# A change to a kernel

A Trainium2 kernel in raw Bass. Each change is traced through the code before it is run; then its result is given, and at the end why.

## The inputs

From the reference program:

~~~python
D_MODEL = 1024
BATCH = 1
SEQ = 256
DEPTH = 1
EPS = 1e-6
ROPE_THETA = 10000.0
Q_BLOCK = 128
A_HEADS = 8
A_HEAD_DIM = 64
A_WIDTH = A_HEADS * A_HEAD_DIM
MOBA_BLOCK = 256
MOBA_TOPK = 3
B_HEADS = 8
B_NOPE = 64
B_ROPE = 32
B_QK = B_NOPE + B_ROPE
B_V = 64
B_Q_RANK = 384
B_KV_RANK = 256
B_WIDTH = B_HEADS * B_V
D_FF = 4 * D_MODEL
IN_SPLITS = (A_WIDTH, A_WIDTH, A_WIDTH, B_Q_RANK, B_KV_RANK, B_ROPE, D_MODEL, D_MODEL)
IN_WIDTH = sum(IN_SPLITS)
kernel_name = "hybrid_gated_moba_mla_block"
_drawn_inputs = setup_inputs
def setup_inputs(seed: int = 0) -> dict:
    key = jax.random.key(seed)
    ks = jax.random.split(key, 15)
    def dense(k, fan_in, shape):
        return jax.random.normal(k, shape, jnp.float32) * fan_in ** -0.5
    def gain(k, shape):
        return 1.0 + 0.02 * jax.random.normal(k, shape, jnp.float32)
    return {
        "x": jax.random.normal(ks[0], (BATCH, SEQ, D_MODEL), jnp.float32),
        "g_mix": gain(ks[1], (DEPTH, D_MODEL)),
        "w_in": dense(ks[2], D_MODEL, (DEPTH, D_MODEL, IN_WIDTH)),
        "b_gate": 0.02 * jax.random.normal(ks[3], (DEPTH, 2, D_MODEL), jnp.float32),
        "g_cq": gain(ks[4], (DEPTH, B_Q_RANK)),
        "w_q_up": dense(ks[5], B_Q_RANK, (DEPTH, B_Q_RANK, B_HEADS * B_QK)),
        "g_ckv": gain(ks[6], (DEPTH, B_KV_RANK)),
        "w_kv_up": dense(ks[7], B_KV_RANK, (DEPTH, B_KV_RANK, B_HEADS * (B_NOPE + B_V))),
        "w_o_a": dense(ks[8], A_WIDTH, (DEPTH, A_WIDTH, D_MODEL)),
        "w_o_b": dense(ks[9], B_WIDTH, (DEPTH, B_WIDTH, D_MODEL)),
        "w_out": dense(ks[10], D_MODEL, (DEPTH, D_MODEL, D_MODEL)),
        "g_mlp": gain(ks[11], (DEPTH, D_MODEL)),
        "w_ff1": dense(ks[12], D_MODEL, (DEPTH, D_MODEL, D_FF)),
        "w_ff2": dense(ks[13], D_FF, (DEPTH, D_FF, D_MODEL)),
        "g_final": gain(ks[14], (D_MODEL,)),
    }
def setup_inputs(seed=0):
    import zlib
    import numpy as np
    out = dict(_drawn_inputs(seed))
    spreads = {}
    factors = {'g_mix': 8.0, 'b_gate': 8.0, 'g_cq': 8.0, 'g_ckv': 8.0, 'g_mlp': 9.054, 'g_final': 8.278}
    for name, (base, spread) in spreads.items():
        noise = np.random.default_rng([zlib.crc32(name.encode()), seed]).standard_normal(out[name].shape)
        drawn = base * np.exp(spread * noise) if base else spread * noise
        out[name] = jnp.asarray(drawn.astype(out[name].dtype))
    for name, factor in factors.items():
        out[name] = (out[name] * factor).astype(out[name].dtype)
    return out
~~~

## The kernel

This version passes the check below. Parts that the changes do not touch are left out, as marked.

~~~python
from contextlib import ExitStack
import numpy as np
import concourse.bass as bass
from concourse import mybir
F32 = mybir.dt.float32
F32R = mybir.dt.float32r
BF16 = mybir.dt.bfloat16
ALU = mybir.AluOpType
ACT = mybir.ActivationFunctionType
AX_X = mybir.AxisListType.X
P = 128
SEQ, D = 256, 1024
TT = SEQ // P
KT = D // P
A_HEADS, A_DIM = 8, 64
A_WIDTH = A_HEADS * A_DIM
B_HEADS, B_NOPE, B_ROPE, B_V = 8, 64, 32, 64
B_QK = B_NOPE + B_ROPE
Q_RANK, KV_RANK = 384, 256
D_FF = 4 * D
EPS = 1e-6
ROPE_THETA = 10000.0
SCALE_A = float(A_DIM) ** -0.5
SCALE_B = float(B_QK) ** -0.5
MASKED = -3.0e38
HALF = 512
COL_QA, COL_KA, COL_VA = 0, A_WIDTH, 2 * A_WIDTH
COL_CQ = 3 * A_WIDTH
COL_CKV = COL_CQ + Q_RANK
CKV_W = KV_RANK + B_ROPE
COL_GATE = COL_CKV + CKV_W
CQ, CKV, KA, QA, VA, QB0, QB1, KVB0, KVB1, GATE0 = range(10)
NGATE = 2 * D // HALF
CHUNKS = GATE0 + NGATE
SHAPE = {CQ: (Q_RANK, KT), CKV: (CKV_W, KT), KA: (HALF, KT), QA: (HALF, KT), VA: (HALF, KT),
         QB0: (4 * B_QK, 3), QB1: (4 * B_QK, 3), KVB0: (HALF, 2), KVB1: (HALF, 2)}
SHAPE.update({GATE0 + n: (HALF, KT) for n in range(NGATE)})
SLOTS = 4
SLOT_W = 2048
UNITS_OF = {}
# ... lines 41 to 45 left out
U_GATE = UNITS_OF[GATE0][0]
U_WO = _u
U_OUT = U_WO + 4
U_FF = U_OUT + 4
FF_CHUNKS = D_FF // HALF
UNITS = U_FF + 4 * FF_CHUNKS
AHEAD = SLOTS - 1
GROUPS = [(path, t, range(h, h + (4 >> t))) for path in range(2) for t in range(TT)
          for h in range(0, 8, 4 >> t)]
NG = len(GROUPS)
G_SLOT = 1
STEPS = 4 * NGATE
S_BANK = 4
S_HALF = HALF // 2
O_GROUP = [max(g for g in range(NG) if GROUPS[g][:2] == (path, t)) for path in range(2) for t in range(TT)]
O_STEP = [g + G_SLOT + 2 for g in O_GROUP]
O_BANK = 7
QK_BANK = (7, 4, 5, 6)
Y_BANK = (2, 0, 2, 0)
WARM_UP = 36
ROW_BANK = (2, 3, 0, 1)
def rope_tables(dim):
    half = dim // 2
    inv = np.power(np.float32(ROPE_THETA), -np.arange(half, dtype=np.float32) / np.float32(half))
    ang = np.arange(SEQ, dtype=np.float32)[:, None] * inv.astype(np.float32)[None, :]
    cos, sin = np.cos(ang).astype(np.float32), np.sin(ang).astype(np.float32)
    c = np.concatenate([cos, cos], axis=1).reshape(TT, P, dim).transpose(1, 0, 2)
    s = np.concatenate([-sin, sin], axis=1).reshape(TT, P, dim).transpose(1, 0, 2)
    return np.ascontiguousarray(np.stack([c, s], axis=1))
def hybrid_block(nc, x, g_mix, w_in, b_gate, g_cq, w_q_up, g_ckv, w_kv_up, w_o_a, w_o_b, w_out,
# ... lines 76 to 84 left out
    with ExitStack() as ctx:
        def sb(name, shape, dt):
            return ctx.enter_context(nc.sbuf_tensor(name, shape, dt))
        def sem(name):
            return ctx.enter_context(nc.semaphore(name))
# ... lines 90 to 102 left out
        rows = sb("rows", [P, 4, HALF], F32)
        prob = sb("prob", [P, 4, HALF], F32)
        k_rope = sb("k_rope", [P, TT, B_ROPE], F32)
        k_tmp = sb("k_tmp", [P, 2, B_ROPE], F32)
# ... lines 107 to 115 left out
        rstd = sb("rstd", [P, 16], F32)
        negmax = sb("negmax", [P, NG, 4], F32)
        rowsum = sb("rowsum", [P, 4, 8], F32)
        rrow = sb("rrow", [P, 4, 8], F32)
        ps = ctx.enter_context(nc.psum_tensor("ps", [P, 8, HALF], F32))
        N_MIX, N_CQ, N_CKV, N_MLP, N_FIN = 0, 2, 4, 6, 8
        R_QA, R_QB = 10, 12
        SSQ_MLP, SSQ_FIN = 6, 10
# ... lines 124 to 133 left out
        tab_landed = sem("tab_landed")
        bias_landed = sem("bias_landed")
        grow_landed = sem("grow_landed")
        first_landed = sem("first_landed")
# ... lines 138 to 162 left out
        qkT_ready = sem("qkT_ready")
        scored = sem("scored")
        max_ready = sem("max_ready")
        p_ready = sem("p_ready")
        p_turned = sem("p_turned")
        pT_ready = sem("pT_ready")
        pv_done = sem("pv_done")
        rrow_ready = sem("rrow_ready")
        p_scaled = sem("p_scaled")
# ... lines 172 to 199 left out
        ACT_READ = {CQ: (lat_rows, 2), CKV: (lat_rows, 4), VA: (act_read, 2), QB0: (rows_act, 2),
                    QB1: (rows_act, 4), KVB0: (rows_act, 6), KVB1: (rows_act, 8)}
        DVE_READ = {CKV: (krope_done, 2), KA: (rows_dve, 2), QA: (rows_dve, 4), QB0: (rows_dve, 6),
                    QB1: (rows_dve, 8)}
        DVE_READ.update({GATE0 + q: (gate_lin, TT * (q + 1)) for q in range(NGATE)})
        def used(u):
            for c in range(CHUNKS):
                first, n, _ = UNITS_OF[c]
                if first <= u < first + n:
                    if u < first + n - 1:
                        return chunk_half, 1 + sum(UNITS_OF[b][1] == 2 for b in range(c))
                    return chunk_done, TT * (c + 1)
            if u < U_OUT:
                return y_done, 4 + u - U_WO + 1
            if u < U_FF:
                return mix_done, 3 + (u - U_OUT) // 2
            return (u_done, 2) if u < U_FF + 2 else (w2_used, u - U_FF - 1)
        def bcast(ap, n):
            return ap.unsqueeze(1).broadcast_to([P, n, ap.shape[-1]])
# ... lines 219 to 235 left out
        def unit_width(u):
            if u >= U_FF:
                return SLOT_W
            s = unit_source(u).shape
            return s[1] * s[2]
        block = ctx.enter_context(nc.Block())
        @block.sync
        def _(sp):
            def load_unit(u):
                s, src = u % SLOTS, unit_source(u)
                dst = raw[:, s, 0:unit_width(u)].rearrange("p (k n) -> p k n", k=src.shape[1])
                if u >= SLOTS:
                    sp.wait_ge(wlo_ready, 2 * (u - SLOTS) + 2)
                if u == 0:
                    half = src.shape[1] // 2
                    sp.dma_start(dst[:, 0:half, :], src[:, 0:half, :]).then_inc(first_landed, 16)
                    dst, src = dst[:, half:, :], src[:, half:, :]
                sp.dma_start(dst, src).then_inc(raw_landed[s], 16)
            def load_ff(c, j):
                s = (U_FF + j) % SLOTS
                sp.wait_ge(wlo_ready, (c * 8) + 2 * (U_FF + j - SLOTS) + 2)
                if j < 2:
                    src = w1_v[:, :, bass.ds(c * HALF + j * 256, 256)]
                    dst = raw[:, s, :].rearrange("p (k n) -> p k n", k=KT)
                else:
                    src = w_ff2[0, bass.ds(c * HALF + (j - 2) * 256, 256), :].rearrange(
                        "(f p) n -> p f n", p=P)
                    dst = raw[:, s, :].rearrange("p (k n) -> p k n", k=2)
                sp.dma_start(dst, src).then_inc(raw_landed[s], 16)
# ... lines 265 to 279 left out
        def _(pool):
# ... lines 281 to 297 left out
            def inverse_root(src, dst, w, width, rest=EPS):
                pool.tensor_scalar(var[:, dst:dst + w], src, 1.0 / width, rest, ALU.mult,
                                   ALU.add).then_inc(var_done, 1)
                n_var[0] += 1
                pool.wait_ge(var_done, n_var[0])
                pool.tensor_tensor(rstd[:, dst:dst + w], var[:, dst:dst + w], neg_half[:, 0:w],
                                   ALU.pow).then_inc(rstd_done, 1)
                n_rstd[0] += 1
                pool.wait_ge(rstd_done, n_rstd[0])
            def scaled(src, dst, factor):
                pool.tensor_scalar(rstd[:, dst:dst + TT], rstd[:, src:src + TT], factor, None,
                                   ALU.mult).then_inc(rstd_done, 1)
                n_rstd[0] += 1
# ... lines 311 to 320 left out
            for t in range(TT):
                pool.dma_start(gates[:, t, :], b_row.partition_broadcast(P)).then_inc(bias_landed, 16)
            pool.wait_ge(scored, NG // 2)
            pool.dma_start(g_mlp_row, g_mlp[0].partition_broadcast(P)).then_inc(grow_landed, 16)
            pool.dma_start(g_fin_row, g_final.partition_broadcast(P)).then_inc(grow_landed, 16)
# ... lines 326 to 334 left out
        RSTD_MIX, RSTD_QA, RSTD_CQ, RSTD_QB, RSTD_CKV, RSTD_MLP, RSTD_FIN = 1, 2, 3, 4, 5, 6, 8
        @block.scalar
        def _(act):
            def copy(dst, src, scale=1.0):
                return nc.scalar.activation(dst, src, ACT.Copy, scale=scale)
            def high(u, h):
                s, w = u % SLOTS, unit_width(u) // 2
                if u == 0:
                    act.wait_ge((first_landed, raw_landed[0])[h], 16)
                elif h == 0:
                    act.wait_ge(raw_landed[s], 16 * (u // SLOTS + 1))
                    if u >= SLOTS:
                        act.wait_ge(*used(u - SLOTS))
                copy(whi[:, s, h * w:(h + 1) * w], raw[:, s, h * w:(h + 1) * w]).then_inc(whi_ready, 1)
            def high_unit(u):
                high(u, 0)
                high(u, 1)
            def squares(src, n, col, junk):
                nc.scalar.activation(junk, src, ACT.Square, accum_out=ssq[:, col:col + 1]).then_inc(ssq_done, 1)
            def chunk(c, t):
                act.wait_ge(chunk_done, TT * c + t + 1)
                return ps[:, 2 * (c % 2) + t, 0:SHAPE[c][0]]
            def qkT_copy(e):
                act.wait_ge(qk_turned, e + 1)
                bank = QK_BANK[e % 4]
                src = ps[:, bank, :].rearrange("p (b s) -> p b s", b=4)
                if e < 4:
                    which, t = 1 - e // 2, e % 2
                    copy(qkT_a[:, which, :, t * P:(t + 1) * P], src).then_inc(qkT_ready, 1)
                else:
                    which, c, t = (e - 4) // 4, (e - 4) % 4 // 2, e % 2
                    copy(qkT_b[0:B_QK, which, 4 * c:4 * c + 4, t * P:(t + 1) * P],
                         src[0:B_QK, :, :]).then_inc(qkT_ready, 1)
            def up_rows(c, t):
# ... lines 369 to 371 left out
                if c >= KVB0:
# ... lines 373 to 375 left out
                    h = 4 * (c - KVB0)
                    copy(v_b[:, t, h * B_V:(h + 4) * B_V].rearrange("p (h n) -> p h n", h=4),
                         src[:, :, B_NOPE:B_NOPE + B_V], r)
                else:
                    act.wait_ge(qk_turned, 2 * (c - QB0) + t + 1)
                    act.wait_ge(rstd_done, RSTD_QB)
                    r = rstd[:, R_QB + t:R_QB + t + 1]
                copy(dst[:, :, 0:B_NOPE], src[:, :, 0:B_NOPE], r).then_inc(rows_act, 1)
            def up_both(c):
                up_rows(c, 0)
                up_rows(c, 1)
# ... lines 387 to 393 left out
            for k in range(KT):
                if k % 2 == 0:
                    act.wait_ge(x_turned, k // 2 + 1)
                copy(xT_hi[:, k, :], ps[:, 4 + k // 2, (k % 2) * SEQ:(k % 2 + 1) * SEQ],
                     gcol[:, k:k + 1]).then_inc(xT_hi_done, 1)
                if k in (1, 3):
# ... lines 400 to 407 left out
            for t in range(TT):
                copy(cq_rows[:, t, :], chunk(CQ, t), rstd[:, N_MIX + t:N_MIX + t + 1]).then_inc(lat_rows, 1)
            act.wait_ge(lat_rows, 2)
            for t in range(TT):
                squares(cq_rows[:, t, :], Q_RANK, N_CQ + t, prob[:, 2 + t, 0:Q_RANK])
            high_unit(5)
            high_unit(6)
            for t in range(TT):
                copy(ckv_rows[:, t, :], chunk(CKV, t)[:, 0:KV_RANK],
                     rstd[:, N_MIX + t:N_MIX + t + 1]).then_inc(lat_rows, 1)
            act.wait_ge(lat_rows, 4)
            for t in range(TT):
                squares(ckv_rows[:, t, :], KV_RANK, N_CKV + t, prob[:, 2 + t, 0:KV_RANK])
            high_unit(7)
            act.wait_ge(gcol_landed, 32)
            for k in range(5):
                if k % 2 == 0:
                    act.wait_ge(latT, k // 2 + 1)
                copy(lat_hi[:, k, :], ps[:, 4 + k // 2, (k % 2) * SEQ:(k % 2 + 1) * SEQ],
                     gcol[:, KT + k:KT + k + 1]).then_inc(latT_hi, 1)
            high_unit(8)
            high_unit(9)
            high_unit(10)
            qkT_copy(0)
            qkT_copy(1)
            high_unit(11)
            high_unit(12)
            qkT_copy(2)
            qkT_copy(3)
            for t in range(TT):
                copy(v_a[:, t, :], chunk(VA, t), rstd[:, N_MIX + t:N_MIX + t + 1]).then_inc(act_read, 1)
            high_unit(13)
            up_both(QB0)
            high_unit(14)
            up_both(QB1)
            high_unit(15)
            qkT_copy(4)
            qkT_copy(5)
            up_both(KVB0)
            high_unit(16)
            qkT_copy(6)
            qkT_copy(7)
            def exps(g):
                path, t, heads = GROUPS[g]
                keys = P * (t + 1)
                act.wait_ge(max_ready, g + 1)
                if g >= 2:
                    act.wait_ge(p_turned, g - 1)
                for i, h in enumerate(heads):
                    col = g % 2 * S_HALF + i // 2 * keys
                    e = nc.scalar.activation(prob[:, g % 2, i * keys:(i + 1) * keys],
                                             ps[:, S_BANK + i % 2, col:col + keys], ACT.Exp,
                                             bias=negmax[:, g, i:i + 1],
                                             accum_out=rowsum[:, 2 * path + t, h:h + 1])
                e.then_inc(p_ready, 1)
            def tanh_rows(q):
                for t in range(TT):
                    act.wait_ge(gate_lin, TT * q + t + 1)
                    nc.scalar.activation(gates[:, t, q * HALF:(q + 1) * HALF],
                                         gates[:, t, q * HALF:(q + 1) * HALF], ACT.Tanh,
                                         scale=0.5).then_inc(gate_done, 1)
            def oT_high(j):
                path, t = divmod(j, 2)
                act.wait_ge(pv_done, O_GROUP[j] + 1)
                copy(oT_hi[:, path, :, t * P:(t + 1) * P],
                     ps[:, O_BANK, :].rearrange("p (b s) -> p b s", b=4)).then_inc(oT_hi_done, 1)
            for s in range(STEPS):
                if s == 0:
                    up_both(KVB1)
                if s < 2:
                    qkT_copy(8 + 2 * s)
                    qkT_copy(9 + 2 * s)
                if s in O_STEP:
                    oT_high(O_STEP.index(s))
                if 0 <= s - G_SLOT < NG:
                    exps(s - G_SLOT)
                high(U_GATE + AHEAD + s // 2, s % 2)
                if s % 4 == 3 and s > 3:
                    tanh_rows(s // 4 - 1)
            tanh_rows(NGATE - 1)
            def turned_high(j, done, ready, t, half, scale=1.0):
                act.wait_ge(done, j + 1)
                copy(xT_hi[:, 4 * half:4 * half + 4, t * P:(t + 1) * P],
                     ps[:, 4 + j, :].rearrange("p (b s) -> p b s", b=4), scale).then_inc(ready, 1)
            high_unit(25)
            turned_high(0, m_turned, mT_hi, 0, 0, 0.5)
            turned_high(1, m_turned, mT_hi, 0, 1, 0.5)
            high_unit(26)
            high_unit(27)
            turned_high(2, m_turned, mT_hi, 1, 0, 0.5)
            high_unit(28)
            high_unit(29)
            turned_high(3, m_turned, mT_hi, 1, 1, 0.5)
            def res_squares(i, done, col):
                act.wait_ge(done, i + 1)
                t, n = divmod(i, 2)
                squares(xs[:, t, n * HALF:(n + 1) * HALF], HALF, col + i, prob[:, i, :])
            res_squares(0, res_done, SSQ_MLP)
            res_squares(1, res_done, SSQ_MLP)
            high(30, 0)
            turned_high(0, h_turned, hT_hi, 0, 0)
            turned_high(1, h_turned, hT_hi, 0, 1)
            high(30, 1)
            high(31, 0)
            res_squares(2, res_done, SSQ_MLP)
            high(31, 1)
            res_squares(3, res_done, SSQ_MLP)
            high_unit(32)
            turned_high(2, h_turned, hT_hi, 1, 0)
            turned_high(3, h_turned, hT_hi, 1, 1)
            def high_ff(c, j, h):
                s = (U_FF + j) % SLOTS
                if h == 0:
                    act.wait_ge(raw_landed[s], c * 16 + 16 * ((U_FF + j) // SLOTS + 1))
                    if j == 3:
                        act.wait_ge(w2_used, c * 2)
                    elif j < 6:
                        act.wait_ge(u_done, c * 2 + j - 3)
                    else:
                        act.wait_ge(w2_used, c * 2 + 1)
                w = SLOT_W // 2
                copy(whi[:, s, h * w:(h + 1) * w], raw[:, s, h * w:(h + 1) * w]).then_inc(whi_ready, 1)
            def relu(c, p):
                act.wait_ge(u_done, c * 2 + p + 1)
                nc.scalar.activation(prob[:, p, :], ps[:, 4 + p, :], ACT.Relu).then_inc(u_relu, 1)
            def u_high(c, p):
                act.wait_ge(u_sq, c * 2 + p + 1)
                copy(lat_hi[:, 2 * p:2 * p + 2, :].rearrange("p a b -> p (a b)"), prob[:, 2 + p, :])\
                    .then_inc(uT_hi_done, 1)
            def mlp_chunk(c, last=False):
# ... lines 538 to 549 left out
            for t in range(TT):
                relu(0, t)
                high(U_FF + 3 + t, 0)
                act.wait_ge(u_turned, t + 1)
                copy(lat_hi[:, 0:4, t * P:(t + 1) * P], ps[:, 6 + t, :].rearrange("p (b s) -> p b s", b=4))\
                    .then_inc(uT_hi_done, 1)
                high(U_FF + 3 + t, 1)
# ... lines 557 to 561 left out
            def final_half(t):
                act.wait_ge(fin_scaled, 2 * t + 2)
                act.wait_ge(rstd_done, RSTD_FIN + t)
                copy(final_rows[:, t, HALF:D], final_rows[:, t, HALF:D],
                     rstd[:, N_FIN + t:N_FIN + t + 1]).then_inc(fin_rows_act, 1)
            for i in range(2 * TT):
# ... lines 568 to 572 left out
            act.dma_start(out_v[:, 1, HALF:D], final_rows[:, 1, HALF:D]).then_inc(out_stored_act, 16)
        @block.vector
        def _(dve):
            def low(u, h):
                s, w = u % SLOTS, unit_width(u) // 2
                dve.wait_ge(whi_ready, 2 * u + h + 1)
                nc.vector.tensor_tensor(wlo[:, s, h * w:(h + 1) * w], raw[:, s, h * w:(h + 1) * w],
                                        whi[:, s, h * w:(h + 1) * w].bitcast(F32),
                                        ALU.subtract).then_inc(wlo_ready, 1)
            def low_unit(u):
                low(u, 0)
                low(u, 1)
            def chunk(c, t):
                dve.wait_ge(chunk_done, TT * c + t + 1)
                return ps[:, 2 * (c % 2) + t, 0:SHAPE[c][0]]
            n_rot = [0]
            def rotate(src, dst, tab, t, r, heads, dim, tmp_a, tmp_b, done, before):
                if before:
                    dve.wait_ge(done, before)
                half = dim // 2
                shape = dict(h=heads)
                a = tmp_a.rearrange("p (h n) -> p h n", **shape)
                b = tmp_b.rearrange("p (h n) -> p h n", **shape)
                cos, sin = bcast(tab[:, 0, t, :], heads), bcast(tab[:, 1, t, :], heads)
                nc.vector.scalar_tensor_tensor(out=a, in0=src, scalar=r, in1=cos, op0=ALU.mult, op1=ALU.mult)
                nc.vector.scalar_tensor_tensor(out=b[:, :, 0:half], in0=src[:, :, half:dim], scalar=r,
                                               in1=sin[:, :, 0:half], op0=ALU.mult, op1=ALU.mult)
                nc.vector.scalar_tensor_tensor(out=b[:, :, half:dim], in0=src[:, :, 0:half], scalar=r,
                                               in1=sin[:, :, half:dim], op0=ALU.mult,
                                               op1=ALU.mult).then_inc(rope_part, 1)
                n_rot[0] += 1
                dve.wait_ge(rope_part, n_rot[0])
                nc.vector.tensor_tensor(dst, a, b, ALU.add).then_inc(done, 1)
            def rotate_a(c):
                for t in range(TT):
                    src = chunk(c, t).rearrange("p (h n) -> p h n", h=A_HEADS)
                    col = (N_MIX if c == KA else R_QA) + t
                    slot = 2 * (c - KA) + t
                    rotate(src, rows[:, slot, :].rearrange("p (h n) -> p h n", h=A_HEADS), tab_a, t,
                           rstd[:, col:col + 1], A_HEADS, A_DIM, prob[:, 0, :],
                           prob[:, 1, :], rows_dve, slot)
            def rotate_qb(c):
                for t in range(TT):
                    src = chunk(c, t).rearrange("p (h n) -> p h n", h=4)[:, :, B_NOPE:B_QK]
                    slot = 2 * (c - QB0) + t
                    dve.wait_ge(rows_act, slot + 1)
                    dst = rows[:, slot, 0:4 * B_QK].rearrange("p (h n) -> p h n", h=4)[:, :, B_NOPE:B_QK]
                    rotate(src, dst, tab_b, t, rstd[:, R_QB + t:R_QB + t + 1], 4, B_ROPE,
                           prob[:, 0, 0:4 * B_ROPE], prob[:, 1, 0:4 * B_ROPE], rows_dve, 4 + slot)
            def spread_kb(c):
                for t in range(TT):
                    slot = 2 * (c - KVB0) + t
                    dve.wait_ge(qk_turned, 4 + slot + 1)
                    dst = rows[:, slot, 0:4 * B_QK].rearrange("p (h n) -> p h n", h=4)[:, :, B_NOPE:B_QK]
                    nc.vector.tensor_copy(dst, bcast(k_rope[:, t, :], 4)).then_inc(rows_dve, 1)
            dve.wait_ge(gmix_landed, 16)
            for k in range(KT):
                dve.wait_ge(xT_hi_done, k // 2 * 2 + 2)
                nc.vector.scalar_tensor_tensor(out=xT_lo[:, k, :],
                                               in0=ps[:, 4 + k // 2, (k % 2) * SEQ:(k % 2 + 1) * SEQ],
                                               scalar=gcol[:, k:k + 1], in1=xT_hi[:, k, :].bitcast(F32),
                                               op0=ALU.mult, op1=ALU.subtract).then_inc(xT_lo_done, 1)
                if k in (1, 3):
                    low(0, k // 2)
            for u in range(1, 7):
                low_unit(u)
            dve.wait_ge(tab_landed, 32)
            dve.wait_ge(rstd_done, RSTD_MIX)
            for t in range(TT):
                dve.wait_ge(lat_rows, 3 + t)
                rotate(chunk(CKV, t)[:, KV_RANK:CKV_W].rearrange("p (h n) -> p h n", h=1),
                       k_rope[:, t:t + 1, :], tab_b, t, rstd[:, N_MIX + t:N_MIX + t + 1], 1, B_ROPE,
                       k_tmp[:, 0, :], k_tmp[:, 1, :], krope_done, t)
            low_unit(7)
            dve.wait_ge(gcol_landed, 32)
            for k in range(5):
                dve.wait_ge(latT_hi, min(k // 2 * 2 + 2, 5))
                nc.vector.scalar_tensor_tensor(out=lat_lo[:, k, :],
                                               in0=ps[:, 4 + k // 2, (k % 2) * SEQ:(k % 2 + 1) * SEQ],
                                               scalar=gcol[:, KT + k:KT + k + 1],
                                               in1=lat_hi[:, k, :].bitcast(F32),
                                               op0=ALU.mult, op1=ALU.subtract).then_inc(latT_lo, 1)
            low_unit(8)
            rotate_a(KA)
            low_unit(9)
            low_unit(10)
            dve.wait_ge(rstd_done, RSTD_QA)
            rotate_a(QA)
            low_unit(11)
            low_unit(12)
            low_unit(13)
            dve.wait_ge(rstd_done, RSTD_QB)
            rotate_qb(QB0)
            low_unit(14)
            rotate_qb(QB1)
            low_unit(15)
            dve.wait_ge(krope_done, 2)
            spread_kb(KVB0)
            low_unit(16)
            def row_max(g):
                path, t, heads = GROUPS[g]
                dve.wait_ge(scored, g // 2 + 1)
                cols = slice(g % 2 * S_HALF, (g % 2 + 1) * S_HALF)
                nc.vector.tensor_reduce(negmax[:, g, 0:len(heads)].rearrange("p (j b) -> p b j", b=2),
                                        ps[:, S_BANK:S_BANK + 2, cols]
                                        .rearrange("p b (j k) -> p b j k", j=len(heads) // 2),
                                        AX_X, ALU.max, negate=True).then_inc(max_ready, 1)
            def pT_copy(g):
                dve.wait_ge(p_turned, g + 1)
                if g >= 2:
                    dve.wait_ge(pv_done, g - 1)
                nc.vector.tensor_copy(prob[:, 2 + g % 2, :], ps[:, 6, :]).then_inc(pT_ready, 1)
            def p_scale(g):
                path, t, heads = GROUPS[g]
                keys, n = P * (t + 1), len(heads)
                r = rrow[:, 2 * path + t, heads[0]:heads[0] + n]
                dve.wait_ge(p_ready, g + 1)
                nc.vector.reciprocal(r, rowsum[:, 2 * path + t, heads[0]:heads[0] + n]).then_inc(rrow_ready, 1)
                dve.wait_ge(rrow_ready, g + 1)
                p = prob[:, g % 2, :].rearrange("p (h k) -> p h k", h=n)
                nc.vector.tensor_tensor(p, p, r.unsqueeze(2).broadcast_to([P, n, keys]),
                                        ALU.mult).then_inc(p_scaled, 1)
            def oT_low(j):
                path, t = divmod(j, 2)
                dve.wait_ge(oT_hi_done, j + 1)
                nc.vector.tensor_tensor(oT_lo[:, path, :, t * P:(t + 1) * P],
                                        ps[:, O_BANK, :].rearrange("p (b s) -> p b s", b=4),
                                        oT_hi[:, path, :, t * P:(t + 1) * P].bitcast(F32),
                                        ALU.subtract).then_inc(oT_lo_done, 1)
            def gate_rows(q):
                for t in range(TT):
                    g = gates[:, t, q * HALF:(q + 1) * HALF]
                    nc.vector.scalar_tensor_tensor(out=g, in0=chunk(GATE0 + q, t),
                                                   scalar=rstd[:, N_MIX + t:N_MIX + t + 1], in1=g,
                                                   op0=ALU.mult, op1=ALU.add).then_inc(gate_lin, 1)
            for s in range(STEPS):
                if s == 0:
                    spread_kb(KVB1)
                if s in O_STEP:
                    oT_low(O_STEP.index(s))
                if 0 <= s - G_SLOT < NG:
                    row_max(s - G_SLOT)
                if 0 <= s - G_SLOT - 1 < NG:
                    pT_copy(s - G_SLOT - 1)
                low(U_GATE + AHEAD + s // 2, s % 2)
                if 0 <= s - G_SLOT < NG:
                    p_scale(s - G_SLOT)
                if s % 4 == 1 and s > 1:
                    if s == 5:
                        dve.wait_ge(bias_landed, 32)
                    gate_rows(s // 4 - 1)
            gate_rows(NGATE - 1)
            def gated(i):
                t, n = divmod(i, 2)
                if i:
                    dve.wait_ge(m_rows, i)
                for path in range(2):
                    q = 2 * path + n
                    dve.wait_ge(gate_done, TT * q + t + 1)
                    dve.wait_ge(y_done, 2 * i + path + 1)
                    m = nc.vector.scalar_tensor_tensor(out=prob[:, path, :],
                                                       in0=gates[:, t, q * HALF:(q + 1) * HALF],
                                                       scalar=1.0, in1=ps[:, Y_BANK[i] + path, :],
                                                       op0=ALU.add, op1=ALU.mult)
                m.then_inc(m_part, 1)
                dve.wait_ge(m_part, i + 1)
                nc.vector.tensor_tensor(rows[:, i, :], prob[:, 0, :], prob[:, 1, :], ALU.add)\
                    .then_inc(m_rows, 1)
            def turned_low(j, hi_done, ready, t, half, scale):
                dve.wait_ge(hi_done, j + 1)
                nc.vector.scalar_tensor_tensor(out=xT_lo[:, 4 * half:4 * half + 4, t * P:(t + 1) * P],
                                               in0=ps[:, 4 + j, :].rearrange("p (b s) -> p b s", b=4),
                                               scalar=scale,
                                               in1=xT_hi[:, 4 * half:4 * half + 4, t * P:(t + 1) * P].bitcast(F32),
                                               op0=ALU.mult, op1=ALU.subtract).then_inc(ready, 1)
            low_unit(25)
            gated(0)
            gated(1)
            turned_low(0, mT_hi, mT_lo, 0, 0, 0.5)
            gated(2)
            turned_low(1, mT_hi, mT_lo, 0, 1, 0.5)
            low_unit(26)
            low_unit(27)
            gated(3)
            turned_low(2, mT_hi, mT_lo, 1, 0, 0.5)
            low_unit(28)
            low_unit(29)
            turned_low(3, mT_hi, mT_lo, 1, 1, 0.5)
            def residual(i, done, ready):
                t, n = divmod(i, 2)
                dve.wait_ge(done, i + 1)
                xr = xs[:, t, n * HALF:(n + 1) * HALF]
                nc.vector.tensor_tensor(xr, ps[:, ROW_BANK[i], :], xr, ALU.add).then_inc(ready, 1)
            def h_norm(t):
                if t == 0:
                    dve.wait_ge(grow_landed, 32)
                dve.wait_ge(rstd_done, RSTD_MLP + t)
                dve.wait_ge(m_turned, 2 * t + 2)
                nc.vector.scalar_tensor_tensor(out=rows[:, 2 * t:2 * t + 2, :].rearrange("p a b -> p (a b)"),
                                               in0=xs[:, t, :], scalar=rstd[:, N_MLP + t:N_MLP + t + 1],
                                               in1=g_mlp_row, op0=ALU.mult, op1=ALU.mult)\
                    .then_inc(h_rows, 1)
# ... lines 775 to 792 left out
            def low_ff(c, j, h):
                s, w = (U_FF + j) % SLOTS, SLOT_W // 2
                dve.wait_ge(whi_ready, c * 8 + 2 * (U_FF + j) + h + 1)
                nc.vector.tensor_tensor(wlo[:, s, h * w:(h + 1) * w], raw[:, s, h * w:(h + 1) * w],
                                        whi[:, s, h * w:(h + 1) * w].bitcast(F32),
                                        ALU.subtract).then_inc(wlo_ready, 1)
            def square(c, p):
                dve.wait_ge(u_relu, c * 2 + p + 1)
                nc.vector.scalar_tensor_tensor(out=prob[:, 2 + p, :], in0=ps[:, 4 + p, :], scalar=0.0,
                                               in1=prob[:, p, :], op0=ALU.max, op1=ALU.mult)\
                    .then_inc(u_sq, 1)
            def u_low(c, p):
                dve.wait_ge(uT_hi_done, c * 2 + p + 1)
                nc.vector.tensor_tensor(lat_lo[:, 2 * p:2 * p + 2, :].rearrange("p a b -> p (a b)"),
                                        prob[:, 2 + p, :],
                                        lat_hi[:, 2 * p:2 * p + 2, :].rearrange("p a b -> p (a b)").bitcast(F32),
                                        ALU.subtract).then_inc(uT_lo_done, 1)
# ... lines 810 to 822 left out
            for t in range(TT):
                square(0, t)
                low(U_FF + 3 + t, 0)
                dve.wait_ge(uT_hi_done, t + 1)
                nc.vector.tensor_tensor(lat_lo[:, 0:4, t * P:(t + 1) * P],
                                        ps[:, 6 + t, :].rearrange("p (b s) -> p b s", b=4),
                                        lat_hi[:, 0:4, t * P:(t + 1) * P].bitcast(F32),
# ... lines 830 to 836 left out
            def final_scaled(i):
                t, n = divmod(i, 2)
                dve.wait_ge(fin_res, i + 1)
                cols = slice(n * HALF, (n + 1) * HALF)
                nc.vector.tensor_tensor(final_rows[:, t, cols], xs[:, t, cols], g_fin_row[:, cols],
                                        ALU.mult).then_inc(fin_scaled, 1)
            def final_half(t):
                dve.wait_ge(fin_scaled, 2 * t + 1)
                dve.wait_ge(rstd_done, RSTD_FIN + t)
                nc.vector.tensor_scalar(final_rows[:, t, 0:HALF], final_rows[:, t, 0:HALF],
                                        rstd[:, N_FIN + t:N_FIN + t + 1], None, ALU.mult)\
                    .then_inc(fin_rows, 1)
# ... lines 849 to 857 left out
        def _(pe):
            def product(dst, a_hi, a_lo, b_hi, b_lo, start, stop):
                nc.tensor.matmul(dst, a_hi, b_hi, start=start, stop=False)
                nc.tensor.matmul(dst, a_hi, b_lo, start=False, stop=False)
                return nc.tensor.matmul(dst, a_lo, b_hi, start=False, stop=stop)
            def turn(bank, srcs, width, done):
                for b, src in enumerate(srcs):
                    m = nc.tensor.transpose(ps[0:width, bank, b * P:(b + 1) * P], src, ident[:, :])
                m.then_inc(done, 1)
            def blocks(ap, w=P):
                return [ap[:, b * w:(b + 1) * w] for b in range(4)]
            def proj(c, k):
# ... lines 870 to 872 left out
                if k % kts == 0:
                    pe.wait_ge(wlo_ready, 2 * u + (1 if kts % 2 == 0 else 2))
                elif kts % 2 == 0 and k % kts == kts // 2:
                    pe.wait_ge(wlo_ready, 2 * u + 2)
                if k == 0 and c - 2 in ACT_READ:
                    pe.wait_ge(*ACT_READ[c - 2])
                if k == 0 and c - 2 in DVE_READ:
                    pe.wait_ge(*DVE_READ[c - 2])
                up = QB0 <= c <= KVB1
                a_hi, a_lo, k0 = (lat_hi, lat_lo, 0 if c < KVB0 else 3) if up else (xT_hi, xT_lo, 0)
                for t in range(TT):
                    m = product(ps[:, 2 * (c % 2) + t, 0:w],
# ... lines 885 to 888 left out
                    if k == kn - 1:
                        m.then_inc(chunk_done, 1)
                if k % kts == kts - 1 and k < kn - 1:
                    m.then_inc(chunk_half, 1)
            def proj_all(c, start=0, end=None):
                for k in range(start, SHAPE[c][1] if end is None else end):
                    proj(c, k)
            def turn_qk(e):
                slot = e % 4
                pe.wait_ge(rows_dve, e + 1)
                if e >= 4:
                    pe.wait_ge(rows_act, e - 4 + 1)
                    pe.wait_ge(qkT_ready, e - 3)
                    turn(QK_BANK[e % 4], blocks(rows[:, slot, 0:4 * B_QK], B_QK), B_QK, qk_turned)
                else:
                    turn(QK_BANK[e % 4], blocks(rows[:, slot, :]), P, qk_turned)
            def turn_latents():
                pe.wait_ge(lat_rows, 4)
                tiles = [cq_rows[:, :, k * P:(k + 1) * P] for k in range(3)] + \
                        [ckv_rows[:, :, k * P:(k + 1) * P] for k in range(2)]
                turn(4, [tiles[k][:, t, :] for k in (0, 1) for t in range(TT)], P, latT)
                turn(5, [tiles[k][:, t, :] for k in (2, 3) for t in range(TT)], P, latT)
                turn(6, [tiles[k][:, t, :] for k in (4,) for t in range(TT)], P, latT)
# ... lines 912 to 943 left out
            proj_all(KVB1)
            def scores(pair):
                path, t, _ = GROUPS[2 * pair]
                keys = P * (t + 1)
                heads = [h for g in (2 * pair, 2 * pair + 1) for h in GROUPS[g][2]]
                if pair == 0:
                    pe.wait_ge(qkT_ready, 11)
                else:
                    pe.wait_ge(p_ready, 2 * pair)
                if pair == NG // 4:
                    pe.wait_ge(qkT_ready, 12)
                n = HALF // keys
                for b in range(2):
                    dst = ps[:, S_BANK + b, :].rearrange("p (j k) -> p j k", j=n)[:, :, t * P:keys]
                    nc.tensor.matmul(dst, ident_h[:, :], bcast(causal[:, :], n), start=True, stop=False,
                                     skip_group_check=True)
                for i, h in enumerate(heads):
                    dst = ps[:, S_BANK + i % 2, i // 2 * keys:(i // 2 + 1) * keys]
                    if path == 0:
                        b = h % 2 * A_DIM
                        q, k = (qkT_a[b:b + A_DIM, w, h // 2, :] for w in range(2))
                    else:
                        q, k = (qkT_b[0:B_QK, w, h, :] for w in range(2))
                    m = nc.tensor.matmul(dst, q[:, t * P:(t + 1) * P], k[:, 0:keys], start=False, stop=True,
                                         skip_group_check=True)
                m.then_inc(scored, 1)
            def turn_p(g):
                pe.wait_ge(p_scaled, g + 1)
                if g == 0:
                    pe.wait_ge(qkT_ready, 12)
                else:
                    pe.wait_ge(pT_ready, g)
                turn(6, blocks(prob[:, g % 2, :]), P, p_turned)
            def values(g):
                path, t, heads = GROUPS[g]
                pe.wait_ge(pT_ready, g + 1)
                if g == 0:
                    pe.wait_ge(act_read, 2)
                if g == NG // 2:
                    pe.wait_ge(rows_act, 8)
                if g - 1 in O_GROUP:
                    pe.wait_ge(oT_lo_done, O_GROUP.index(g - 1) + 1)
                v = (v_a, v_b)[path]
                for i in range(0, len(heads), 2):
                    for kb in range(t + 1):
                        for j in (i, i + 1):
                            h, b = heads[j], j * (t + 1) + kb
                            m = nc.tensor.matmul(ps[h % 2 * 64:h % 2 * 64 + 64, O_BANK, h // 2 * P:(h // 2 + 1) * P],
                                                 v[:, kb, h * 64:(h + 1) * 64],
                                                 prob[:, 2 + g % 2, b * P:(b + 1) * P],
                                                 start=(kb == 0), stop=(kb == t))
                m.then_inc(pv_done, 1)
            for s in range(STEPS):
                c, k = GATE0 + s // 4, 2 * (s % 4)
                if s == 1:
                    turn_qk(10)
                    turn_qk(11)
                if 0 < s - G_SLOT < NG and (s - G_SLOT) % 2 == 0:
                    scores((s - G_SLOT) // 2)
                proj(c, k)
                if s == 0:
                    turn_qk(8)
                    turn_qk(9)
                if 0 <= s - G_SLOT - 1 < NG:
                    turn_p(s - G_SLOT - 1)
                if s == G_SLOT:
                    scores(0)
                proj(c, k + 1)
                if 0 <= s - G_SLOT - 1 < NG:
                    values(s - G_SLOT - 1)
            def mixer_out(i):
                t, n = divmod(i, 2)
                for path in range(2):
# ... lines 1017 to 1019 left out
                    if path == 0:
# ... lines 1021 to 1023 left out
                        elif i == 1:
                            pe.wait_ge(gate_lin, TT * NGATE)
                        else:
                            pe.wait_ge(m_part, i - 1)
                    for k in range(4):
# ... lines 1029 to 1033 left out
            def turn_m(i):
                pe.wait_ge(m_rows, i + 1)
                if i == 0:
                    pe.wait_ge(p_ready, NG)
                turn(4 + i, blocks(rows[:, i, :]), P, m_turned)
            def out_proj(i, k0, k1):
                t, n = divmod(i, 2)
                for k in range(k0, k1):
                    u = U_OUT + 2 * n + k // 4
                    if t == 0 and k % 4 == 0:
                        pe.wait_ge(wlo_ready, 2 * u + 2)
                    m = product(ps[:, ROW_BANK[i], :], xT_hi[:, k, t * P:(t + 1) * P], xT_lo[:, k, t * P:(t + 1) * P],
                                whi[:, u % SLOTS, k % 4 * HALF:(k % 4 + 1) * HALF],
                                wlo[:, u % SLOTS, k % 4 * HALF:(k % 4 + 1) * HALF], k == 0, k == KT - 1)
                if k1 == KT:
                    m.then_inc(mix_done, 1)
# ... lines 1050 to 1065 left out
            def turn_h(t):
                pe.wait_ge(h_rows, t + 1)
                for half in range(2):
                    turn(4 + 2 * t + half, blocks(rows[:, 2 * t + half, :]), P, h_turned)
            turn_h(0)
            out_proj(3, 0, KT)
            def mlp_in(p):
                s = (U_FF + p) % SLOTS
                for f in range(2):
                    for k in range(KT):
                        w = slice(k * 256 + f * P, k * 256 + (f + 1) * P)
                        m = product(ps[:, 4 + p, f * SEQ:(f + 1) * SEQ], whi[:, s, w], wlo[:, s, w],
                                    xT_hi[:, k, :], xT_lo[:, k, :], k == 0, k == KT - 1)
                return m
            def mlp_out_tile(t, p, order, first, end):
                s = (U_FF + 2 + p) % SLOTS
                for f, n in order:
                    w = slice(f * D + n * HALF, f * D + (n + 1) * HALF)
                    a = (slice(None), 2 * p + f, slice(t * P, (t + 1) * P))
                    m = product(ps[:, ROW_BANK[2 * t + n], :], lat_hi[a], lat_lo[a], whi[:, s, w], wlo[:, s, w],
                                first and p == 0 and f == 0, end and f == 1)
                    if end and f == 1:
                        m.then_inc(ff_done, 1)
                return m
            def mlp_out(c, p, last):
                pe.wait_ge(wlo_ready, c * 8 + 2 * (U_FF + 2 + p) + 2)
                pe.wait_ge(uT_lo_done, c * 2 + p + 1)
                end = last and p == 1
                for t in range(TT):
                    m = mlp_out_tile(t, p, [(f, n) for n in range(2) for f in range(2)] if end else
                                     [(f, n) for f in range(2) for n in range(2)], False, end)
                if not end:
                    m.then_inc(w2_used, 1)
            def mlp_in_rows(t, p, k0=0, k1=KT):
                s = (U_FF + p) % SLOTS
                for k in range(k0, k1):
                    w = slice(k * 256, (k + 1) * 256)
                    m = product(ps[:, 4 + t, p * 256:(p + 1) * 256], xT_hi[:, k, t * P:(t + 1) * P],
                                xT_lo[:, k, t * P:(t + 1) * P], whi[:, s, w], wlo[:, s, w], k == 0, k == KT - 1)
                if p == 1 and k1 == KT:
                    m.then_inc(u_done, 1)
            def turn_u(t):
                pe.wait_ge(u_sq, t + 1)
                turn(6 + t, blocks(prob[:, 2 + t, :]), P, u_turned)
# ... lines 1110 to 1135 left out
            def mlp_chunk(c, last):
                for p in range(2):
                    pe.wait_ge(wlo_ready, c * 8 + 2 * (U_FF + p) + 2)
                    mlp_in(p).then_inc(u_done, 1)
                for p in range(2):
                    mlp_out(c, p, last)
# ... lines 1142 to 1144 left out
_INS = ["x", "g_mix", "w_in", "b_gate", "g_cq", "w_q_up", "g_ckv", "w_kv_up", "w_o_a", "w_o_b", "w_out",
        "g_mlp", "w_ff1", "w_ff2", "g_final"]
_OUTS = [((1, SEQ, D), "float32")]
def kernel(**inputs):
# ... lines 1149 to 1154 left out
    for name, value in given:
        a = np.ascontiguousarray(value)
        arrays[f"in_{name}_dram"] = a
        args.append(nc.dram_tensor(f"in_{name}_dram", a.shape, mybir.dt.from_np(a.dtype), kind="ExternalInput").ap())
    for i, (shape, dtype) in enumerate(_OUTS):
        dt = mybir.dt.from_np(np.dtype(dtype))
        args.append(nc.dram_tensor(f"out_{i}_dram", shape, dt, kind="ExternalOutput").ap())
# ... lines 1162 to 1165 left out
~~~

## The check

Each version is built for the chip and then run in the instruction-level simulator with its race detector on. The run must end, and the outputs must be finite and agree with the reference within bounds. A version can fail by a data race, a semaphore race, a deadlock, NaN or inf, wrong values, a read of memory that it has not written, or a refusal by the build. The simulator fills memory that was never written with NaN and refuses most reads of bytes that still belong to an earlier tile.

## Change 1, to the kernel above

~~~diff
--- before.py
+++ after.py
@@ -471,6 +471,11 @@
                 act.wait_ge(pv_done, O_GROUP[j] + 1)
                 copy(oT_hi[:, path, :, t * P:(t + 1) * P],
                      ps[:, O_BANK, :].rearrange("p (b s) -> p b s", b=4)).then_inc(oT_hi_done, 1)
+            def pT_copy(g):
+                act.wait_ge(p_turned, g + 1)
+                if g >= 2:
+                    act.wait_ge(pv_done, g - 1)
+                copy(prob[:, 2 + g % 2, :], ps[:, 6, :]).then_inc(pT_ready, 1)
             for s in range(STEPS):
                 if s == 0:
                     up_both(KVB1)
@@ -479,11 +484,13 @@
                     qkT_copy(9 + 2 * s)
                 if s in O_STEP:
                     oT_high(O_STEP.index(s))
-                if 0 <= s - G_SLOT < NG:
-                    exps(s - G_SLOT)
                 high(U_GATE + AHEAD + s // 2, s % 2)
                 if s % 4 == 3 and s > 3:
                     tanh_rows(s // 4 - 1)
+                if 0 <= s - G_SLOT < NG:
+                    exps(s - G_SLOT)
+                if 0 <= s - G_SLOT - 1 < NG:
+                    pT_copy(s - G_SLOT - 1)
             tanh_rows(NGATE - 1)
             def turned_high(j, done, ready, t, half, scale=1.0):
                 act.wait_ge(done, j + 1)
@@ -677,11 +684,6 @@
                                         ps[:, S_BANK:S_BANK + 2, cols]
                                         .rearrange("p b (j k) -> p b j k", j=len(heads) // 2),
                                         AX_X, ALU.max, negate=True).then_inc(max_ready, 1)
-            def pT_copy(g):
-                dve.wait_ge(p_turned, g + 1)
-                if g >= 2:
-                    dve.wait_ge(pv_done, g - 1)
-                nc.vector.tensor_copy(prob[:, 2 + g % 2, :], ps[:, 6, :]).then_inc(pT_ready, 1)
             def p_scale(g):
                 path, t, heads = GROUPS[g]
                 keys, n = P * (t + 1), len(heads)
@@ -710,17 +712,16 @@
                     spread_kb(KVB1)
                 if s in O_STEP:
                     oT_low(O_STEP.index(s))
-                if 0 <= s - G_SLOT < NG:
-                    row_max(s - G_SLOT)
-                if 0 <= s - G_SLOT - 1 < NG:
-                    pT_copy(s - G_SLOT - 1)
+                if s % 4 == 0 and s > 0:
+                    if s == 4:
+                        dve.wait_ge(bias_landed, 32)
+                    gate_rows(s // 4 - 1)
                 low(U_GATE + AHEAD + s // 2, s % 2)
                 if 0 <= s - G_SLOT < NG:
+                    if (s - G_SLOT) % 2 == 0:
+                        row_max(s - G_SLOT)
+                        row_max(s - G_SLOT + 1)
                     p_scale(s - G_SLOT)
-                if s % 4 == 1 and s > 1:
-                    if s == 5:
-                        dve.wait_ge(bias_landed, 32)
-                    gate_rows(s // 4 - 1)
             gate_rows(NGATE - 1)
             def gated(i):
                 t, n = divmod(i, 2)
~~~

### Trace

1. The hunks in order.
 - ACT gains `pT_copy(g)`. It waits `p_turned` and `pv_done`, reads PSUM bank 6, writes `prob[:, 2 + g % 2, :]` and increments `pT_ready`.
 - The ACT step loop moves `exps` behind `high` and `tanh_rows`, with `pT_copy(s - 2)` after it.
 - DVE loses `pT_copy`, and with it the waits on `p_turned` and `pv_done`.
 - The DVE step loop drops the early `row_max` and moves `gate_rows` to `s % 4 == 0` before `low`, with the `bias_landed` wait at s = 4. It calls `row_max` twice at odd s, just before `p_scale`.

2. Constants. t = 0 gives groups of 4 heads (2 per path) and t = 1 gives groups of 2 heads (4 per path), so NG = 12. STEPS = 16, O_GROUP = 1, 5, 7, 11 and O_STEP = 4, 8, 10, 14. `S_BANK` = 4, so scores lie in banks 4 and 5, with even groups in columns 0-255 and odd groups in 256-511.

3. New ACT `pT_copy`: are its operands legal and its bytes free? ScalarE may read PSUM and write SBUF, and both sides are fp32 of 512 columns.
 - Bank 6 is written by `turn(6, ...)`, and `act.wait_ge(p_turned, g + 1)` covers that.
 - The next turn waits `pe.wait_ge(pT_ready, g)`.
 - For g = 2, `prob[:, 2, :]` was read by `values(0)`, and `pv_done` ≥ 1 covers it.
 - For g = 11, `pv_done` ≥ 10 means `values(9)` finished, the last user of slot 3.
 `pT_ready` still receives 12 increments, all from ACT in group order.

4. Does the ACT order deadlock?
 - First trips. At s = 1, `qkT_copy(10)` and `qkT_copy(11)` precede `exps(0)`. PE step 1 turns both, then runs `scores(0)` after `qkT_ready` ≥ 11, so `row_max(0)` can run and `exps(0)` follows. At s = 2, `high` takes unit U_GATE+4 and needs unit U_GATE used, which is `chunk_half` from the end of PE step 1. PE step 1 has no `turn_p`, so it reaches that point.
 - Middle trip, s = 6. `high` needs PE step 5 finished. That step has `scores(2)` waiting `p_ready` ≥ 4 (`exps(3)`, ACT step 4) and `turn_p(3)` waiting `p_scaled` ≥ 4 (DVE step 4) and `pT_ready` ≥ 3 (`pT_copy(2)`, ACT step 4). All are earlier steps. `exps(5)` then needs `max_ready` ≥ 6, given by DVE step 5, and `pT_copy(4)` needs `turn_p(4)` in PE step 6, whose needs are met by step 5.
 - Last trips. `exps(11)` is at s = 12 and `pT_copy(11)` at s = 13. `oT_high(3)` at s = 14 needs `pv_done` ≥ 12 from `values(11)` in PE step 13.
 No cycle appears in the printed waits.

5. `gate_rows(0)` at DVE step 4 waits `chunk_done` for GATE0, finished in PE step 3, which needs nothing from DVE step 4. `proj` at step 8 needs `gate_lin` ≥ 2, which now comes four steps earlier. `tanh_rows(0)` at ACT step 7 waits the same count. `bias_landed` comes from DMAs issued before the pool's `scored` wait. Some pool lines in front of them are left out, but nothing printed makes those DMAs depend on DVE step 4. The final `gate_rows(3)` stays after the loop, so rows 0, 1, 2, 3 are all done.

6. The waits that left DVE with `pT_copy`: does `gated(0)` still write `prob[:, 0, :]` safely after `turn_p`? It waits `y_done` ≥ 1, which PE raises after all its turns, and the Trainium skill's TensorE page states that matmuls complete in program order; a transpose is a matmul in transpose mode. `p_scale(g)` waits `p_ready` ≥ g + 1, and `exps(g)` had waited `p_turned` ≥ g - 1, which frees that `prob` slot. `turn_m(2)` writes bank 6 after PE itself waited `pT_ready` ≥ 12 in `values(11)`. These closures hold.

7. The double `row_max`: are counts and data right? At odd s, groups s - 1 and s belong to one pair, and both wait `scored` ≥ (s - 1)/2 + 1. Steps 1, 3, ..., 11 cover groups 0 to 11 exactly. Each group has its own `negmax[:, g, ...]`, and `exps(g)` waits `max_ready` ≥ g + 1. Before the next pair overwrites, `scores(pair)` waits `p_ready` ≥ 2·pair, which implies all maxima of the preceding pair. Data values are in order.

8. What orders `row_max(1)` on DVE against `exps(0)` on ACT? At step 1, DVE issues `row_max(0)`, which raises `max_ready` to 1, and then `row_max(1)` at once, whose `scored` wait is already met. `row_max(1)` reads `ps[:, S_BANK:S_BANK + 2, cols]`, banks 4 and 5, columns 256-511, on all 128 partitions. `exps(0)` needs only `max_ready` ≥ 1 and reads `ps[:, S_BANK + i % 2, col:col + keys]`, also banks 4 and 5, on all partitions, columns 0-255. Neither waits for the other.
 The columns are disjoint, but the Trainium skill's PSUM page states that two different engines on one bank and quadrant collide, ScalarE reads against VectorE reads included, even at disjoint columns.

9. Did the code before order this pair? Yes. `row_max(1)` sat in step 2, behind `p_scale(0)`, whose `dve.wait_ge(p_ready, g + 1)` holds DVE until `exps(0)` has finished. Now that wait is behind the second `row_max`. The same opening recurs at s = 3, 5, 7, 9 and 11, with `exps(2)`, `exps(4)` and so on.
 Elsewhere the kernel keeps ACT and DVE reads of one bank apart at bank level. For xT, `dve.wait_ge(xT_hi_done, k // 2 * 2 + 2)` waits for both halves of a bank, more than the data needs. `rotate` for CKV waits `lat_rows` 3 + t, though its columns differ from those ACT copies.

10. Other ACT against DVE pairs: `pT_copy` reads bank 6, which DVE no longer touches in the loop. `gate_rows` reads banks 0-3, which ACT reads in this loop only for KVB1 at s = 0, before `rows_act` frees them for GATE0+1. `oT_low` waits `oT_hi_done`. Those are ordered.

11. Ranking: there is no deadlock, and values and counts are right. The unordered reads of banks 4 and 5 by `exps(2p)` and `row_max(2p + 1)` are met first, at step 1. Their overlap is probable, because both are released as soon as `row_max(0)` completes. The forecast is a PSUM bank conflict. The remaining doubt is whether the detector counts two reads.

Verdict before the run: it fails with a data race (chance of passing: 20 in 100).

### Result

The version failed with a data race.

~~~text
PsumBankConflict: PSUM bank conflict (core 0): Activation READ(ps) and the earlier DVE READ(ps) both use PSUM bank 4, partitions 0-31, and nothing orders them: the earlier instruction is DVE instruction #95 and engine Activation is only synchronized with DVE instructions through #94.
Prior Instruction I-897 : DVE TensorReduce wait:S[scored]>=1 out=[dt.float32@negmax_set+4:[[48, 128], [1, 2], [2, 2]]] in=[dt.float32@ps_set+2304:[[4096, 128], [512, 2], [128, 2], [1, 128]]] op=AluOpType.max axis=AxisListType.X negate=True  update:S[max_ready]++1
Current Instruction I-415 : ACT Activation wait:S[max_ready]>=1 out=[dt.float32@prob_set:[[2048, 128], [1, 128]], dt.float32@rowsum_set:[[32, 128], [1, 1]]] in=[dt.float32@ps_set+2048:[[4096, 128], [1, 128]], dt.float32@negmax_set:[[48, 128], [1, 1]], 1, 0] func=ActivationFunctionType.Exp 
~~~

## Trying a fix

Steps 8 and 9 found it. DVE #95 is `row_max(1)` (`ps_set+2304`: bank 4, column 256); `max_ready`>=1 orders ACT I-415, `exps(0)`, only through #94, `row_max(0)`. The `exps` wait must count both maxima of the pair, which covers every pair.

~~~diff
--- before.py
+++ after.py
@@ -451,5 +451,5 @@
                 path, t, heads = GROUPS[g]
                 keys = P * (t + 1)
-                act.wait_ge(max_ready, g + 1)
+                act.wait_ge(max_ready, g // 2 * 2 + 2)
                 if g >= 2:
                     act.wait_ge(p_turned, g - 1)
~~~

For g = 0, 2, ..., 10 the wait becomes g + 2, so `row_max(g + 1)` has finished before `exps(g)` reads banks 4 and 5; odd g keep g + 1. The largest count is 12, which DVE reaches. The second maximum needs only `scored`, already met, so no cycle arises. The next pair's maxima stay behind `p_ready` and `scored`. The remaining risk is a second fault in the moved `pT_copy` or `gate_rows`, which the first stop hid. Chance of passing: 90 in 100.

The patched version passed the check.

The pass confirms that with `act.wait_ge(max_ready, g // 2 * 2 + 2)` nothing else in the change fails this check; the patched version was not run on a chip. The patch cures the fault: no exp of a pair starts before both maxima are done. It gives up only the overlap of an even group's exps with the odd group's maximum and keeps every line of the change.

## Why change 1 failed

The rule is the PSUM page's: ScalarE-read with VectorE-read on one bank and quadrant raises the collision error and mostly gives the readers wrong data, even at disjoint columns, so a run on a chip could go wrong too, where the two reads overlap in time. Before the change, `p_scale(0)` stood between the two maxima, and its wait on `p_ready` held the second until `exps(0)` ended.

The trace in hindsight. The forecast before the run was right, and step 8 decided it. Step 9 correctly gives the lost protection. The doubt left in step 11, whether the detector counts two reads, is settled by "Activation READ(ps) and the earlier DVE READ(ps)". The patched version keeps the ACT `pT_copy`, the later `exps` and the moved `gate_rows`, so its pass supports steps 3 to 6 there. The repeats at s = 3 to 11 do not appear in the message. Step 5 leaned on left-out pool lines for `bias_landed`, and said so.

To carry over. When reads of a PSUM bank by one engine are batched or moved ahead of a wait, check that the semaphore releasing another engine onto that bank counts the last of those reads, or that the reads not counted wait until the other engine has finished there: on trn2 ScalarE and VectorE reads of one bank and quadrant that overlap in time collide even at disjoint columns.
